# A change to a kernel

A Trainium2 kernel in Tile for eight cores. Each change is traced through the code before it is run; then its result is given, and at the end why.

## The reference

~~~python
import jax, jax.numpy as jnp
from jax import lax
import numpy as np
D_MODEL = 1024
BATCH = 1
SEQ = 1024
DEPTH = 1
CHUNK = 64
N_META = 16
Q_BLOCK = 128
EPS = 1e-6
NEG_INF = -1e30
ROPE_BASE = 10000.0
FOX_HEADS = 8
FOX_HEAD_DIM = D_MODEL // (2 * FOX_HEADS)
FOX_WIDTH = FOX_HEADS * FOX_HEAD_DIM
MLA_HEADS = 8
MLA_NOPE_DIM = 64
MLA_ROPE_DIM = 32
MLA_V_DIM = D_MODEL // (2 * MLA_HEADS)
MLA_Q_RANK = D_MODEL // 4
MLA_KV_RANK = D_MODEL // 8
MLA_QK_DIM = MLA_NOPE_DIM + MLA_ROPE_DIM
MLA_WIDTH = MLA_HEADS * MLA_V_DIM
D_MIX = FOX_WIDTH + MLA_WIDTH
IN_SPLITS = (FOX_WIDTH, FOX_WIDTH, FOX_WIDTH, FOX_HEADS, FOX_WIDTH,
             MLA_Q_RANK, MLA_KV_RANK, MLA_ROPE_DIM, MLA_WIDTH)
D_IN = sum(IN_SPLITS)
kernel_name = "hybrid_fox_mla_parallel_heads"
def _rmsnorm(x, g):
    xf = x.astype(jnp.float32)
    r = lax.rsqrt(jnp.mean(xf * xf, axis=-1, keepdims=True) + EPS)
    return (xf * r * g.astype(jnp.float32)).astype(x.dtype)
def _rope(x, cos, sin):
    half = x.shape[-1] // 2
    x1, x2 = x[..., :half], x[..., half:]
    c, s = cos[None, :, None, :], sin[None, :, None, :]
    return jnp.concatenate([x1 * c - x2 * s, x1 * s + x2 * c], axis=-1)
def _chunk_id(p):
    return jnp.where(p < N_META, 0, 1 + (p - N_META) // CHUNK)
def _chunk_end(p):
    if p < N_META:
        return N_META
    return N_META + ((p - N_META) // CHUNK + 1) * CHUNK
def _block_sweep(q, k, v, scale, key_end, mask_and_bias):
    L = q.shape[1]
    outs = []
    for q0 in range(0, L, Q_BLOCK):
        kend = key_end(q0)
        s = jnp.einsum('bqhd,bkhd->bhqk', q[:, q0:q0 + Q_BLOCK], k[:, :kend]).astype(jnp.float32) * scale
        s = mask_and_bias(s, q0, kend)
        p = jax.nn.softmax(s, axis=-1).astype(v.dtype)
        outs.append(jnp.einsum('bhqk,bkhd->bqhd', p, v[:, :kend]))
    return jnp.concatenate(outs, axis=1)
def _layer(x, norm_pre, norm_post, w_in, b_f, q_norm, w_uq, kv_norm, w_ukv, w_out, cos, sin):
    B, L, _ = x.shape
    h = _rmsnorm(x, norm_pre)
    proj = h @ w_in
    (fq, fk, fv, f_logit, f_gate, c_q, c_kv, k_r, m_gate) = jnp.split(
        proj, np.cumsum(IN_SPLITS)[:-1].tolist(), axis=-1)
    fq = fq.reshape(B, L, FOX_HEADS, FOX_HEAD_DIM)
    fk = fk.reshape(B, L, FOX_HEADS, FOX_HEAD_DIM)
    fv = fv.reshape(B, L, FOX_HEADS, FOX_HEAD_DIM)
    log_f = jax.nn.log_sigmoid((f_logit + b_f).astype(jnp.float32))
    cum = jnp.cumsum(log_f, axis=1).transpose(0, 2, 1)
    def fox_mask_bias(s, q0, kend):
        qpos = q0 + jnp.arange(Q_BLOCK)
        kpos = jnp.arange(kend)
        decay = cum[:, :, q0:q0 + Q_BLOCK, None] - cum[:, :, None, :kend]
        return jnp.where(kpos[None, :] <= qpos[:, None], s + decay, NEG_INF)
    fox = _block_sweep(fq, fk, fv, FOX_HEAD_DIM ** -0.5,
                       lambda q0: q0 + Q_BLOCK, fox_mask_bias)
    fox = fox.reshape(B, L, FOX_WIDTH) * jax.nn.silu(f_gate)
    q = (_rmsnorm(c_q, q_norm) @ w_uq).reshape(B, L, MLA_HEADS, MLA_QK_DIM)
    q = jnp.concatenate([q[..., :MLA_NOPE_DIM], _rope(q[..., MLA_NOPE_DIM:], cos, sin)], axis=-1)
    kv = (_rmsnorm(c_kv, kv_norm) @ w_ukv).reshape(B, L, MLA_HEADS, MLA_NOPE_DIM + MLA_V_DIM)
    k_nope, mv = kv[..., :MLA_NOPE_DIM], kv[..., MLA_NOPE_DIM:]
    k_rope = _rope(k_r[:, :, None, :], cos, sin)
    k = jnp.concatenate([k_nope, jnp.broadcast_to(k_rope, (B, L, MLA_HEADS, MLA_ROPE_DIM))], axis=-1)
    def mla_mask(s, q0, kend):
        cq = _chunk_id(q0 + jnp.arange(Q_BLOCK))
        ck = _chunk_id(jnp.arange(kend))
        return jnp.where(ck[None, :] <= cq[:, None], s, NEG_INF)
    mla = _block_sweep(q, k, mv, MLA_QK_DIM ** -0.5,
                       lambda q0: min(L, _chunk_end(q0 + Q_BLOCK - 1)), mla_mask)
    mla = mla.reshape(B, L, MLA_WIDTH) * jax.nn.silu(m_gate)
    y = jnp.concatenate([fox, mla], axis=-1) @ w_out
    return x + _rmsnorm(y, norm_post)
def setup_float32(seed: int = 0) -> dict:
    key = jax.random.key(0)
    ks = jax.random.split(key, 14)
    n = jax.random.normal
    f32 = jnp.float32
    return {
        "x": n(ks[0], (BATCH, SEQ, D_MODEL), f32),
        "meta": n(ks[1], (N_META, D_MODEL), f32),
        "norm_pre": 1.0 + 0.05 * n(ks[2], (DEPTH, D_MODEL), f32),
        "norm_post": 1.0 + 0.05 * n(ks[3], (DEPTH, D_MODEL), f32),
        "w_in": n(ks[4], (DEPTH, D_MODEL, D_IN), f32) * D_MODEL ** -0.5,
        "b_f": 2.0 + 0.5 * n(ks[5], (DEPTH, FOX_HEADS), f32),
        "q_norm": 1.0 + 0.05 * n(ks[6], (DEPTH, MLA_Q_RANK), f32),
        "w_uq": n(ks[7], (DEPTH, MLA_Q_RANK, MLA_HEADS * MLA_QK_DIM), f32) * MLA_Q_RANK ** -0.5,
        "kv_norm": 1.0 + 0.05 * n(ks[8], (DEPTH, MLA_KV_RANK), f32),
        "w_ukv": n(ks[9], (DEPTH, MLA_KV_RANK, MLA_HEADS * (MLA_NOPE_DIM + MLA_V_DIM)), f32) * MLA_KV_RANK ** -0.5,
        "w_out": n(ks[10], (DEPTH, D_MIX, D_MODEL), f32) * D_MIX ** -0.5,
    }
def reference_float32(x, meta, norm_pre, norm_post, w_in, b_f, q_norm, w_uq, kv_norm, w_ukv, w_out):
    B, S, D = x.shape
    L = S + N_META
    Lp = ((L + Q_BLOCK - 1) // Q_BLOCK) * Q_BLOCK
    h = jnp.concatenate([
        jnp.broadcast_to(meta.astype(x.dtype)[None], (B, N_META, D)),
        x,
        jnp.zeros((B, Lp - L, D), x.dtype)], axis=1)
    pos = jnp.arange(Lp, dtype=jnp.float32)
    inv_freq = ROPE_BASE ** (-jnp.arange(0, MLA_ROPE_DIM, 2, dtype=jnp.float32) / MLA_ROPE_DIM)
    ang = pos[:, None] * inv_freq[None, :]
    cos, sin = jnp.cos(ang).astype(x.dtype), jnp.sin(ang).astype(x.dtype)
    for l in range(DEPTH):
        h = _layer(h, norm_pre[l], norm_post[l], w_in[l], b_f[l], q_norm[l], w_uq[l],
                   kv_norm[l], w_ukv[l], w_out[l], cos, sin)
    return h[:, N_META:N_META + S]
_drawn_inputs = setup_float32
def setup_float32(seed=0):
    import zlib
    import numpy as np
    out = dict(_drawn_inputs(seed))
    spreads = {}
    factors = {'q_norm': 5.054, 'kv_norm': 3.14}
    for name, (base, spread) in spreads.items():
        noise = np.random.default_rng([zlib.crc32(name.encode()), seed]).standard_normal(out[name].shape)
        drawn = base * np.exp(spread * noise) if base else spread * noise
        out[name] = __import__('jax').numpy.asarray(drawn.astype(out[name].dtype))
    for name, factor in factors.items():
        out[name] = (out[name] * factor).astype(out[name].dtype)
    return out
def setup_inputs():
    return {k: jnp.asarray(v).astype(jnp.bfloat16) for k, v in setup_float32(0).items()}
def reference(**inputs):
    out = reference_float32(**{k: v.astype(jnp.float32) for k, v in inputs.items()})
    return jax.tree.map(lambda v: v.astype(jnp.bfloat16), out)
~~~

## The kernel

This version passes the check below. Parts that the changes do not touch are left out, as marked.

~~~python
import numpy as np
import ml_dtypes
from concourse import mybir
import concourse.bass as bass
from concourse.masks import make_identity
BF = mybir.dt.bfloat16
F32 = mybir.dt.float32
A = mybir.AluOpType
AF = mybir.ActivationFunctionType
X = mybir.AxisListType.X
PSUM = bass.MemoryType.PSUM
NEG = -1e30
# ... lines 13 to 15 left out
def _consts():
# ... lines 17 to 25 left out
    cb = np.concatenate([triS, triT, mlaS, mlaT, upper, group, metacol], axis=1).astype(bf)
# ... lines 27 to 29 left out
    rope = np.concatenate([np.cos(ang), np.sin(ang)], axis=1).astype(np.float32)
    return cb, rope
def kernel(tc, ins, outs):
    nc = tc.nc
    cb_np, rope_np = _consts()
    ALL = [list(range(8))]
# ... lines 36 to 38 left out
    with tc.tile_pool(name="sb", bufs=1) as pool, \
            tc.tile_pool(name="rot", bufs=3) as rot, \
            tc.tile_pool(name="pp", bufs=1, space=PSUM) as pp, \
            tc.manual_schedule():
        def bank(tag, bufs, dt=F32, n=512):
            return pp.tile([128, n], dt, name=tag, tag=tag, bufs=bufs)
        def col(ap, n):
            return ap.rearrange("p (k o) -> p k o", o=1).broadcast_to([128, ap.shape[1], n])
        junkw = pool.tile([128, 512], BF, name="junkw")
        nc.vector.memset(junkw[:].bitcast(F32), 0.0)
        xT = pool.tile([128, 8, 1024], BF, name="xT")
# ... lines 50 to 52 left out
        def load_x(t0, t1):
            nc.sync.dma_start_transpose(out=xT[:, :, 128 * t0:128 * t1], in_=x[128 * t0:128 * t1, :])
# ... lines 55 to 59 left out
        dpid = nc.vector.partition_id()
# ... lines 61 to 63 left out
        def load_w(eng, i, dst, off, n=64):
            eng.dma_start(out=dst, in_=w_in[:, :, bass.ds(i * n + off, n)])
# ... lines 66 to 82 left out
        cb = pool.tile([128, 769], BF, name="cb")
        nc.sync.dma_start(out=cb[:], in_=cb_d[:, :])
        triS, triT, mlaS, mlaT = (cb[:, 128 * n:128 * n + 128] for n in range(4))
        bfb = pool.tile([128, 1], BF, name="bfb")
        nc.sync.dma_start(out=bfb[:], in_=ins["b_f"][0:1, bass.ds(pid, 1)].partition_broadcast(128))
        norms = pool.tile([128, 3], BF, name="norms")
        nc.sync.dma_start(out=norms[:, 0:2], in_=ins["q_norm"][0].rearrange("(k p) -> p k", p=128))
        nc.sync.dma_start(out=norms[:, 2:3], in_=ins["kv_norm"][0].rearrange("(k p) -> p k", p=128))
        rope_d = nc.inline_tensor(rope_np)
        rope_own = pool.tile([128, 32], F32, name="rope_own")
        nc.sync.dma_start(out=rope_own[:], in_=rope_d[bass.ds(pid * 128, 128), :])
# ... lines 94 to 100 left out
        nc.sync.dma_start(out=wukv_own[:], in_=ins["w_ukv"][0][:, bass.ds(pid * 128, 128)])
# ... lines 102 to 104 left out
        def late_loads():
# ... lines 106 to 109 left out
            for g in range(4):
                nc.sync.dma_start(out=gpost[32 * g:32 * g + 32, :],
                                  in_=ins["norm_post"][0, 256 * g:256 * g + 256].partition_broadcast(32))
                nc.sync.dma_start(out=xres[32 * g:32 * g + 32, :, :],
                                  in_=xv[bass.ds(pid * 32, 32), :, 256 * g:256 * g + 256])
        eps = pool.tile([128, 1], F32, name="eps")
        nc.vector.memset(eps[:], EPS)
        onec = pool.tile([128, 1], BF, name="onec")
        nc.vector.memset(onec[:], 1.0)
        one32 = pool.tile([128, 1], F32, name="one32")
        nc.vector.memset(one32[:], 1.0)
        ones9 = pool.tile([128, 9], F32, name="ones9")
        nc.vector.memset(ones9[:], 1.0)
        gps0 = pp.tile([128, 8], BF, name="gps0", tag="C", bufs=1)
        nc.tensor.transpose(gps0[:], g8[:], ident_t[0:8, 0:8])
        gpre = pool.tile([128, 8], BF, name="gpre")
        nc.vector.tensor_copy(gpre[:], gps0[:])
        metaG = pool.tile([128, 8, 128], BF, name="metaG")
        pay = pool.tile([128, 8, 322], BF, name="pay")
        qT = pool.tile([128, 1024], BF, name="qT")
        kT = pool.tile([128, 1152], BF, name="kT")
        nc.gpsimd.memset(qT[64:128, :].bitcast(F32), 0.0)
        nc.gpsimd.memset(kT[64:128, :].bitcast(F32), 0.0)
        nc.gpsimd.memset(qT[64:67, :], 1.0)
        nc.gpsimd.memset(kT[96:97, 0:1040], 1.0)
        V = pool.tile([128, 9, 65], BF, name="V")
        nc.gpsimd.memset(V[:, 0:8, 64:65], 1.0)
        ones32 = pool.tile([128, 128], F32, name="ones32")
        nc.gpsimd.memset(ones32[:], 1.0)
        ones32 = ones32[:]
        mcol = {}
        for h in ("fox", "mla"):
            mcol[h] = pool.tile([128, 8, 3], F32, name=f"mcol_{h}")
            nc.gpsimd.memset(mcol[h][:], -3e38)
        kn = pool.tile([128, 8, 97], BF, name="kn")
        nc.gpsimd.memset(kn[:, :, 96:97], 1.0)
        nc.gpsimd.tensor_tensor(metaG[:], xTm[:], col(gpre[:], 128), A.mult)
# ... lines 147 to 164 stand in the diff
        nc.vector.tensor_tensor(wqk[:, :, 64:128], wqk_raw[:, :, 64:128], col(gpre[:], 64), A.mult)
        def fold_wn(c0, c1):
            nc.vector.tensor_tensor(wn[:, :, c0:c1], wn_raw[:, :, c0:c1], col(gpre[:], c1 - c0), A.mult)
        def warm(n, w=512):
            ps = bank("B", 2)
            for _ in range(n):
                nc.tensor.matmul(ps[:, 0:w], lhsT=junkw[:, 0:128], rhs=junkw[:, 0:w], start=True, stop=True)
        r = pool.tile([128, 9], F32, name="r")
# ... lines 173 to 181 stand in the diff
            return xTm[:] if t == 8 else xT[:, :, 128 * t:128 * t + 128]
        def rstd(dst, src, n):
            nc.scalar.activation(dst, src, AF.Ln, bias=eps[:], scale=1.0 / n)
            nc.scalar.activation(dst, dst, AF.Exp, scale=-0.5)
        sqs, qkb, natb = {}, {}, {}
        def square(t):
            sqs[t] = rot.tile([128, 8, 128], BF, name="sq", tag="sq", bufs=5)
            nc.scalar.activation(sqs[t][:], blk(t), AF.Square)
        def qk_mm(t):
            if t % 2 == 0:
                qkb[t] = bank("A", 3)
            ps, src = qkb[t - t % 2], blk(t)
            for k in range(8):
                nc.tensor.matmul(ps[:, 128 * (t % 2):128 * (t % 2) + 128], lhsT=wqk[:, k, :], rhs=src[:, k, :],
                                 start=(k == 0), stop=(k == 7))
        def ss_mm(t):
            for k in range(8):
                nc.tensor.matmul(ssall[:, t:t + 1], lhsT=sqs[t][:, k, :], rhs=onec[:], start=(k == 0), stop=(k == 7))
        def r_of(t0, n):
            rr = r[:, t0:t0 + n]
            rstd(rr, ssall[:, t0:t0 + n], 1024)
            nc.vector.tensor_copy(rh[:, t0:t0 + n], rr)
# ... lines 204 to 210 stand in the diff
                                 start=(k == 0), stop=(k == 7))
        def rb_mm(t0, n):
            rb = bank("C", 1)
            for u in range(n):
                j = t0 + u
                o = rb[:, 128 * u:128 * u + 128]
                nc.tensor.matmul(o, lhsT=rh[:, j:j + 1].to_broadcast([128, 128]), rhs=ident, start=True, stop=False)
                nc.tensor.matmul(o, lhsT=rl[:, j:j + 1].to_broadcast([128, 128]), rhs=ident, start=False, stop=True)
            nc.scalar.copy(rbs[:, 128 * t0:128 * (t0 + n)], rb[:, 0:128 * n])
        def evac(t0, n):
            c0, w, rr = 128 * t0, 128 * n, r[:, t0:t0 + n]
            src = natb[t0][:, 0:193 * n].rearrange("p (b c) -> p b c", b=n)
            zz = z[:, 0:1] if t0 == 8 else z[:, 1 + t0:1 + t0 + n]
# ... lines 224 to 242 stand in the diff
        ncum = pool.tile([128, 9], F32, name="ncum")
        n3 = pool.tile([128, 9, 3], BF, name="n3")
        def logf():
            nc.vector.tensor_scalar(z[:], z[:], bf32[:, 0:1], None, A.add)
            nc.vector.scalar_tensor_tensor(nz[:], z[:], -1.0, z[:], A.mult, A.min)
            nc.scalar.activation(nz[:], nz[:], AF.Exp)
            nc.scalar.activation(nz[:], nz[:], AF.Ln, bias=one32[:])
            nc.vector.scalar_tensor_tensor(lf[:], z[:], 0.0, nz[:], A.min, A.subtract)
            nc.vector.tensor_tensor(lf[:, 0:1], lf[:, 0:1], mcolmask, A.mult)
            nc.vector.memset(pre[:, 0:1], 0.0)
            nc.vector.tensor_tensor_scan(pre[:, 1:9], ones9[:, 0:8], lf[:, 0:8], 0.0, A.mult, A.add)
        def cum_mm():
          cps = bank("C", 1)
          nc.tensor.matmul(cps[:, 0:9], lhsT=upper, rhs=lf[:], start=True, stop=False)
          nc.tensor.matmul(cps[:, 0:9], lhsT=ones32, rhs=pre[:], start=False, stop=True)
          nc.vector.tensor_scalar(ncum[:], cps[:, 0:9], -1.0, None, A.mult)
          nc.vector.tensor_tensor(ncum[:, 0:1], ncum[:, 0:1], mcolmask, A.mult)
          for s in range(3):
              nc.vector.tensor_copy(n3[:, :, s], ncum[:])
              if s < 2:
                  nc.vector.tensor_tensor(ncum[:], ncum[:], n3[:, :, s], A.subtract)
# ... lines 264 to 270 stand in the diff
                nn = 128 * len(tiles)
                if c == 0:
                    nc.scalar.copy(kT[64:67, 512 * c:512 * c + nn], cr[0:3, 0:nn])
                else:
                    nc.vector.tensor_copy(kT[64:67, 512 * c:512 * c + nn], cr[0:3, 0:nn])
        ownG = pool.tile([128, 8, 128], BF, name="ownG")
        rown = pool.tile([128, 1], F32, name="rown")
        qn = pool.tile([128, 8, 96], BF, name="qn")
        rp = pool.tile([128, 8, 64], F32, name="rp")
        e = pool.tile([128, 8, 322], BF, name="e")
        def rope(dst, src, tab, nh, scl, eng=None):
            eng = eng or nc.vector
            c = tab[:, 0:16].rearrange("p (o f) -> p o f", o=1).broadcast_to([128, nh, 16])
            s = tab[:, 16:32].rearrange("p (o f) -> p o f", o=1).broadcast_to([128, nh, 16])
            tmp = rot.tile([128, nh, 64], F32, name="rp", tag=f"rp{nh}", bufs=2)
            for o, (xs, t) in enumerate((((0, 16), c), ((16, 32), s), ((0, 16), s), ((16, 32), c))):
                if scl is None:
                    eng.tensor_tensor(tmp[:, :, 16 * o:16 * o + 16], src[:, :, xs[0]:xs[1]], t, A.mult)
                else:
                    eng.scalar_tensor_tensor(tmp[:, :, 16 * o:16 * o + 16], src[:, :, xs[0]:xs[1]], scl, t, A.mult, A.mult)
            eng.tensor_tensor(dst[:, :, 0:16], tmp[:, :, 0:16], tmp[:, :, 16:32], A.subtract)
            eng.tensor_tensor(dst[:, :, 16:32], tmp[:, :, 32:48], tmp[:, :, 48:64], A.add)
        latb = {}
        ro, rm = rown[:], r[:, 8:9]
        cl = pool.tile([128, 416], BF, name="cl")
        clm = pool.tile([128, 160], BF, name="clm")
        junk = pool.tile([128, 256], F32, name="junk")
        s2 = pool.tile([128, 3], F32, name="s2")
# ... lines 299 to 317 stand in the diff
            tp = bank("B", 2, BF, 1024)
# ... lines 319 to 327 stand in the diff
                 rope_meta[:], 1, None, nc.gpsimd)
        def mla_q(n):
            qp = bank("A", 3)
            for k in range(2):
# ... lines 332 to 345 stand in the diff
            nc.scalar.activation(knm[:, 0:64], kvm[:, 0:64], AF.Copy, scale=rs2[:, 2:3])
            nc.scalar.activation(Vm[:, 0:64], kvm[:, 64:128], AF.Copy, scale=rs2[:, 2:3])
        def mla_tk():
            tk = bank("B", 2, BF, 1024)
            for hh in range(8):
                nc.tensor.transpose(tk[0:97, 128 * hh:128 * hh + 128], kn[:, hh, :], ident)
            nc.scalar.copy(pay[0:97, :, 128:256], tk[0:97, :].rearrange("p (h c) -> p h c", h=8))
        def mla_tm():
            tm = bank("C", 1, BF, 1024)
            nc.tensor.transpose(tm[0:97, 0:128], knm[:], ident)
            nc.scalar.copy(kTm[0:97, :], tm[0:97, 0:128])
        def mla_tq():
            tq = bank("B", 2, BF, 1024)
            for hh in range(8):
                nc.tensor.transpose(tq[0:96, 128 * hh:128 * hh + 128], qn[:, hh, :], ident)
            nc.vector.tensor_copy(pay[0:96, :, 0:128], tq[0:96, :].rearrange("p (h c) -> p h c", h=8))
        def mla_send():
            with tc.collective(replica_groups=ALL, shared_outs=[e[:]], sems=1) as cc:
                (s0,) = cc.sems
                inc = cc.remote_dma_broadcast_einops(e[:], pay[:], remote_sem=s0, rearrange="R P S F -> S P R F")
                cc.wait_inc(s0, inc, acquire=[e[:]])
        def q_of(h, i, rows):
            return qT[0:rows, 128 * i:128 * i + 128] if h == "fox" else e[0:rows, i, 0:128]
        def k_of(h, j, rows):
            if h == "fox":
                return kT[0:rows, 128 * j:128 * j + 128]
            return kTm[0:rows, :] if j == 8 else e[0:rows, j, 128:256]
        def v_of(h, j):
            if h == "fox":
                return V[:, j, :]
            return Vm[:] if j == 8 else e[:, j, 256:321]
        def kspan(h, j0, j1, rows):
            if h == "fox":
                return kT[0:rows, 128 * j0:128 * j1].rearrange("p (j c) -> p j c", c=128)
            return e[0:rows, j0:j1, 128:256]
        def max_meta(h):
            ps = bank("B", 2)
            for i in range(8):
                nc.tensor.matmul(ps[:, 16 * i:16 * i + 16], lhsT=q_of(h, i, 128), rhs=k_of(h, 8, 128)[:, 0:16],
                                 start=True, stop=True)
            nc.vector.tensor_reduce(mcol[h][:, :, 2], ps[:, 0:128].rearrange("p (i c) -> p i c", i=8), axis=X, op=A.max)
        def max_block(h, i):
            for c in range(i // 4 + 1):
                j0, j1 = 4 * c, min(i + 1, 4 * c + 4)
                n = 128 * (j1 - j0)
                ps = bank("B", 2)
                last = j1 == i + 1
                nc.tensor.matmul(ps[:, 0:n], lhsT=q_of(h, i, 128), rhs=kspan(h, j0, j1, 128), start=True, stop=not last)
# ... lines 394 to 417 stand in the diff
        def finish_block(h, i):
            O = Obank.pop((h, i))
# ... lines 420 to 426 stand in the diff
                if j == 8:
                    Obank[h, i] = bank("O", 2)[:, 0:65]
                nc.tensor.matmul(Obank[h, i], lhsT=P[:, 128 * u:128 * u + 128], rhs=v_of(h, j),
                                 start=(j == 8), stop=(j == i))
                if j == i:
                    finish_block(h, i)
        def soft_group(grp):
            ps = bank("A", 3)
            for u, (h, i, j) in enumerate(grp):
                o = ps[:, 128 * u:128 * u + 128]
                diag = j == i
                nc.tensor.matmul(o, lhsT=k_of(h, j, 128), rhs=q_of(h, i, 128), start=True, stop=not diag)
                if diag:
                    nc.tensor.matmul(o, lhsT=ident, rhs=triT if h == "fox" else mlaT, start=False, stop=True)
            P = rot.tile([128, 512], BF, name="P", tag="P", bufs=4)
            n = 128 * len(grp)
            nc.scalar.activation(P[:, 0:n], ps[:, 0:n], AF.Exp, scale=1.0 if grp[0][0] == "fox" else 96.0 ** -0.5)
            pend.append((P, grp))
            if len(pend) > 2:
                flush()
        def groups(h, i0, i1):
            tiles = [(h, i, j) for i in range(i0, i1) for j in [8] + list(range(i + 1))]
            return [tiles[n:n + 4] for n in range(0, len(tiles), 4)]
        yw = outs[0][0]
        def piece(p):
            tp2 = bank("B", 2, BF, 1024)
            for u in range(2):
                nc.tensor.transpose(tp2[:, 128 * u:128 * u + 128], mix[:, 2 * p + u, :], ident)
            mt = rot.tile([128, 8, 32], BF, name="mt", tag="mt", bufs=2)
            nc.vector.tensor_copy(mt[:].rearrange("p s f -> p (s f)"), tp2[:, 0:256])
            em = rot.tile([128, 8, 32], BF, name="em", tag="em", bufs=2)
            with tc.collective(replica_groups=ALL, shared_outs=[em[:]], sems=1) as cc:
                (s0,) = cc.sems
                inc = cc.remote_dma_broadcast_einops(em[:], mt[:], remote_sem=s0, rearrange="R P S F -> S P R F")
                cc.wait_inc(s0, inc, acquire=[em[:]])
            return em
        def outproj(p, em):
            yp = bank("A", 3)
            for rr_ in range(8):
                for g in range(4):
                    nc.tensor.matmul(yp[32 * g:32 * g + 32, 0:256], lhsT=em[:, rr_, :], rhs=wout[:, rr_, 256 * g:256 * g + 256],
                                     start=(rr_ == 0), stop=(rr_ == 7), tile_position=(0, 32 * g))
            js = rot.tile([128, 256], F32, name="js", tag="js", bufs=2)
            s1 = rot.tile([128, 1], F32, name="s1", tag="s1", bufs=2)
            nc.scalar.activation(js[:], yp[:, 0:256], AF.Square, accum_out=s1[:])
            gps = bank("C", 1)
            nc.tensor.matmul(gps[:, 0:1], lhsT=group, rhs=s1[:], start=True, stop=True)
            r1 = rot.tile([128, 1], F32, name="r1", tag="r1", bufs=2)
            rstd(r1[:], gps[:, 0:1], 1024)
            t1 = rot.tile([128, 256], F32, name="t1", tag="t1", bufs=2)
            nc.vector.scalar_tensor_tensor(t1[:], yp[:, 0:256], r1[:, 0:1], gpost[:], A.mult, A.mult)
            yo = rot.tile([128, 256], BF, name="yo", tag="yo", bufs=2)
            nc.vector.tensor_tensor(yo[:], t1[:], xres[:, p, :], A.add)
            yg = rot.tile([128, 8, 256], BF, name="yg", tag="yg", bufs=2)
            with tc.collective(replica_groups=ALL, shared_outs=[yg[:]], sems=1) as cc:
                (s0,) = cc.sems
                inc = cc.remote_dma_broadcast_einops(yg[:], yo[:], remote_sem=s0, repeat="R p f -> S p R f")
                cc.wait_inc(s0, inc, acquire=[yg[:]])
            for g in range(4):
                dst = yw[256 * p:256 * p + 256, 256 * g:256 * g + 256].rearrange("(r t) f -> t r f", r=8)
                nc.sync.dma_start(out=dst, in_=yg[32 * g:32 * g + 32, :, :])
        warm(8)
        square(0)
        qk_mm(0)
        warm(2)
        square(1)
        qk_mm(1)
        ss_mm(0)
# ... lines 495 to 615 stand in the diff
        outproj(2, ems[2])
        outproj(3, ems[3])
~~~

## The check

Each version is built for the chip and then run in the instruction-level simulator with its race detector on. The run must end, and the outputs must be finite and agree with the reference within bounds. A version can fail by a data race, a semaphore race, a deadlock, NaN or inf, wrong values, a read of memory that it has not written, or a refusal by the build. The simulator fills memory that was never written with NaN and refuses most reads of bytes that still belong to an earlier tile. Tile gives a tile its slot at its first write; tiles of one tag take their slots in the order in which the code first writes them, while other ready work may be reordered; a deadlock over slots is found when the kernel is built.

## Change 1, to the kernel above

~~~diff
--- before.py
+++ after.py
@@ -147,18 +147,19 @@
         nc.gpsimd.memset(pay[:].bitcast(F32), 0.0)
         nc.gpsimd.memset(pay[:, :, 320:321], 1.0)
         upper_t = pool.tile([128, 257], F32, name="upper_t")
-        nc.gpsimd.tensor_copy(upper_t[:], cb[:, 512:769])
         upper, group, mcolmask = upper_t[:, 0:128], upper_t[:, 128:256], upper_t[:, 256:257]
         knm = pool.tile([128, 97], BF, name="knm")
         Vm = pool.tile([128, 65], BF, name="Vm")
         kTm = pool.tile([128, 128], BF, name="kTm")
         nc.gpsimd.memset(kTm[:].bitcast(F32), 0.0)
-        for dst in (V[:, 8, 64:65], knm[:, 96:97], Vm[:, 64:65]):
-            nc.gpsimd.tensor_copy(dst, mcolmask)
         norm32 = pool.tile([128, 3], F32, name="norm32")
-        nc.gpsimd.tensor_copy(norm32[:], norms[:])
         bf32 = pool.tile([128, 1], F32, name="bf32")
-        nc.gpsimd.tensor_copy(bf32[:], bfb[:])
+        def late_setup():
+            nc.gpsimd.tensor_copy(upper_t[:], cb[:, 512:769])
+            for dst in (V[:, 8, 64:65], knm[:, 96:97], Vm[:, 64:65]):
+                nc.gpsimd.tensor_copy(dst, mcolmask)
+            nc.gpsimd.tensor_copy(norm32[:], norms[:])
+            nc.gpsimd.tensor_copy(bf32[:], bfb[:])
         wn = pool.tile([128, 8, 193], BF, name="wn")
         wqk = pool.tile([128, 8, 128], BF, name="wqk")
         nc.vector.scalar_tensor_tensor(wqk[:, :, 0:64], wqk_raw[:, :, 0:64], 0.125, col(gpre[:], 64), A.mult, A.mult)
@@ -173,9 +174,6 @@
         rh = pool.tile([128, 9], BF, name="rh")
         rl = pool.tile([128, 9], BF, name="rl")
         z = pool.tile([128, 9], F32, name="z")
-        gates = pool.tile([128, 8, 128], F32, name="gates")
-        gE = pool.tile([128, 8, 128], F32, name="gE")
-        gs = pool.tile([128, 8, 128], BF, name="gs")
         rbs = pool.tile([128, 1152], F32, name="rbs")
         ssall = bank("O", 2)
         def blk(t):
@@ -204,7 +202,7 @@
             nc.vector.tensor_tensor(rl[:, t0:t0 + n], rr, rh[:, t0:t0 + n], A.subtract)
         def nat_mm(t):
             if t % 2 == 0:
-                natb[t] = bank("B", 2)
+                natb[t] = bank("O", 2) if t == 8 else bank("B", 2)
             ps, src = natb[t - t % 2], blk(t)
             for k in range(8):
                 nc.tensor.matmul(ps[:, 193 * (t % 2):193 * (t % 2) + 193], lhsT=src[:, k, :], rhs=wn[:, k, :],
@@ -224,19 +222,22 @@
             nc.vector.tensor_tensor(zz, src[:, :, 192], rr, A.mult)
             nc.vector.tensor_tensor(V[:, t0:t0 + n, 0:64], src[:, :, 0:64], col(rr, 64), A.mult)
             if t0 < 8:
-                nc.vector.tensor_tensor(gates[:, t0:t0 + n, :], src[:, :, 64:192], col(rr, 128), A.mult)
+                nc.vector.tensor_tensor(gates[t0 // 4][:, t0 % 4:t0 % 4 + n, :], src[:, :, 64:192], col(rr, 128), A.mult)
         def evac_qk(t0, n):
             c0, w = 128 * t0, 128 * n
             if t0 < 8:
                 nc.vector.tensor_tensor(qT[0:64, c0:c0 + w], qkb[t0][0:64, 0:w], rbs[0:64, c0:c0 + w], A.mult)
             nc.vector.tensor_tensor(kT[0:64, c0:c0 + w], qkb[t0][64:128, 0:w], rbs[64:128, c0:c0 + w], A.mult)
-        def silu(t0, n):
-            gh = gE[:, t0:t0 + n, :]
-            nc.gpsimd.tensor_scalar(gh, gates[:, t0:t0 + n, :], -1.0, 80.0, A.mult, A.min)
-            nc.scalar.activation(gh, gh, AF.Exp)
-            nc.scalar.activation(gh, gh, AF.Ln, bias=one32[:])
-            nc.scalar.activation(gh, gh, AF.Exp, scale=-1.0)
-            nc.gpsimd.tensor_tensor(gs[:, t0:t0 + n, :], gates[:, t0:t0 + n, :], gh, A.mult)
+        gates = [pool.tile([128, 4, 128], F32, name=f"gates{h}") for h in range(2)]
+        gE = [pool.tile([128, 4, 128], F32, name=f"gE{h}") for h in range(2)]
+        gs = [pool.tile([128, 4, 128], BF, name=f"gs{h}") for h in range(2)]
+        def silu_a(h):
+            nc.gpsimd.tensor_scalar(gE[h][:], gates[h][:], -1.0, 80.0, A.mult, A.min)
+        def silu_b(h):
+            nc.scalar.activation(gE[h][:], gE[h][:], AF.Exp)
+            nc.scalar.activation(gE[h][:], gE[h][:], AF.Ln, bias=one32[:])
+            nc.scalar.activation(gE[h][:], gE[h][:], AF.Exp, scale=-1.0)
+            nc.gpsimd.tensor_tensor(gs[h][:], gates[h][:], gE[h][:], A.mult)
         nz = pool.tile([128, 9], F32, name="nz")
         lf = pool.tile([128, 9], F32, name="lf")
         pre = pool.tile([128, 9], F32, name="pre")
@@ -264,7 +265,7 @@
         def cum_rows():
             for c in range(3):
                 tiles = range(4 * c, min(9, 4 * c + 4))
-                cr = bank("C", 1)
+                cr = bank("B", 2) if c < 2 else bank("C", 1)
                 for u, j in enumerate(tiles):
                     src = 0 if j == 8 else j + 1
                     nc.tensor.matmul(cr[0:3, 128 * u:128 * u + 128], lhsT=n3[:, src, :], rhs=ident, start=True, stop=True)
@@ -299,19 +300,20 @@
         rs2 = pool.tile([128, 3], F32, name="rs2")
         cT = pool.tile([128, 512], BF, name="cT")
         kr1 = pool.tile([128, 1, 32], BF, name="kr1")
+        qr = pool.tile([128, 8, 32], F32, name="qr")
         def mla_lat():
             nc.vector.tensor_copy(rown[:], r[:, bass.ds(dpid, 1)])
             lat = bank("A", 3)
             for k in range(8):
                 nc.tensor.matmul(lat[:, 0:416], lhsT=ownG[:, k, :], rhs=wlat[:, k, :], start=(k == 0), stop=(k == 7))
-            latm = bank("A", 3)
+            latm = bank("O", 2)
             for k in range(8):
                 nc.tensor.matmul(latm[:, 0:160], lhsT=metaG[:, k, :], rhs=wlat[:, k, 256:416], start=(k == 0), stop=(k == 7))
             nc.vector.tensor_scalar(cl[:], lat[:, 0:416], ro, None, A.mult)
             nc.vector.tensor_scalar(clm[:], latm[:, 0:160], rm, None, A.mult)
-            nc.scalar.activation(junk[:], lat[:, 0:256], AF.Square, scale=ro, accum_out=s2[:, 0:1])
-            nc.scalar.activation(junk[:, 0:128], lat[:, 256:384], AF.Square, scale=ro, accum_out=s2[:, 1:2])
-            nc.scalar.activation(junk[:, 0:128], latm[:, 0:128], AF.Square, scale=rm, accum_out=s2[:, 2:3])
+            nc.scalar.activation(junk[:], cl[:, 0:256], AF.Square, accum_out=s2[:, 0:1])
+            nc.scalar.activation(junk[:, 0:128], cl[:, 256:384], AF.Square, accum_out=s2[:, 1:2])
+            nc.scalar.activation(junk[:, 0:128], clm[:, 0:128], AF.Square, accum_out=s2[:, 2:3])
             rstd(rs2[:, 0:1], s2[:, 0:1], 256)
             rstd(rs2[:, 1:3], s2[:, 1:3], 128)
         def mla_tp():
@@ -319,9 +321,9 @@
             for n in range(3):
                 nc.tensor.transpose(tp[:, 128 * n:128 * n + 128], cl[:, 128 * n:128 * n + 128], ident)
             nc.tensor.transpose(tp[:, 384:512], clm[:, 0:128], ident)
-            nc.scalar.activation(cT[:, 0:128], tp[:, 0:128], AF.Copy, scale=norm32[:, 0:1])
+            nc.vector.tensor_scalar(cT[:, 0:128], tp[:, 0:128], norm32[:, 0:1], None, A.mult)
             nc.vector.tensor_scalar(cT[:, 128:256], tp[:, 128:256], norm32[:, 1:2], None, A.mult)
-            nc.scalar.activation(cT[:, 256:512], tp[:, 256:512], AF.Copy, scale=norm32[:, 2:3])
+            nc.vector.tensor_scalar(cT[:, 256:512], tp[:, 256:512], norm32[:, 2:3], None, A.mult)
             rope(kr1[:], cl[:, 384:416].rearrange("p (o f) -> p o f", o=1), rope_own[:], 1, None, nc.gpsimd)
             nc.gpsimd.tensor_copy(kn[:, :, 64:96], kr1[:].broadcast_to([128, 8, 32]))
             rope(knm[:, 64:96].rearrange("p (o f) -> p o f", o=1), clm[:, 128:160].rearrange("p (o f) -> p o f", o=1),
@@ -332,14 +334,20 @@
                 nc.tensor.matmul(qp[:, 0:384], lhsT=cT[:, 128 * k:128 * k + 128], rhs=wuq[:, k, 384 * n:384 * n + 384],
                                  start=(k == 0), stop=(k == 1))
             v = qp[:, 0:384].rearrange("p (h c) -> p h c", h=4)
+            nc.scalar.activation(qr[:, 4 * n:4 * n + 4, :], v[:, :, 64:96], AF.Copy, scale=rs2[:, 0:1])
             nc.scalar.activation(qn[:, 4 * n:4 * n + 4, 0:64], v[:, :, 0:64], AF.Copy, scale=rs2[:, 0:1])
-            rope(qn[:, 4 * n:4 * n + 4, 64:96], v[:, :, 64:96], rope_own[:], 4, rs2[:, 0:1])
+            if n == 1:
+                rope(qn[:, :, 64:96], qr[:], rope_own[:], 8, None)
         def mla_kv(n):
             kvp = bank("A", 3)
             nc.tensor.matmul(kvp[:], lhsT=cT[:, 256:384], rhs=wukv[:, 512 * n:512 * n + 512], start=True, stop=True)
             v = kvp[:].rearrange("p (h c) -> p h c", h=4)
-            nc.vector.tensor_scalar(kn[:, 4 * n:4 * n + 4, 0:64], v[:, :, 0:64], rs2[:, 1:2], None, A.mult)
-            nc.scalar.activation(pay[:, 4 * n:4 * n + 4, 256:320], v[:, :, 64:128], AF.Copy, scale=rs2[:, 1:2])
+            if n == 0:
+                nc.scalar.activation(kn[:, 0:4, 0:64], v[:, :, 0:64], AF.Copy, scale=rs2[:, 1:2])
+                nc.scalar.activation(pay[:, 0:4, 256:320], v[:, :, 64:128], AF.Copy, scale=rs2[:, 1:2])
+            else:
+                nc.vector.tensor_scalar(kn[:, 4:8, 0:64], v[:, :, 0:64], rs2[:, 1:2], None, A.mult)
+                nc.vector.tensor_scalar(pay[:, 4:8, 256:320], v[:, :, 64:128], rs2[:, 1:2], None, A.mult)
         def mla_kvm():
             kvm = bank("C", 1)
             nc.tensor.matmul(kvm[:, 0:128], lhsT=cT[:, 384:512], rhs=wukv_own[:], start=True, stop=True)
@@ -394,24 +402,23 @@
                 if last:
                     nc.tensor.matmul(ps[:, n - 128:n], lhsT=ident, rhs=triS if h == "fox" else mlaS, start=False, stop=True)
                 nc.vector.tensor_reduce(mcol[h][:, i, c:c + 1], ps[:, 0:n], axis=X, op=A.max)
-            if i % 4 == 3:
-                half = i // 4
-                m1 = rot.tile([128, 4], F32, name="m1", tag="m1")
-                nc.vector.tensor_reduce(m1[:], mcol[h][:, 4 * half:4 * half + 4, :], axis=X, op=A.max)
-                mb = rot.tile([128, 4], BF, name="mb", tag="mb")
+            if i % 2:
+                m1 = rot.tile([128, 2], F32, name="m1", tag="m1")
+                nc.vector.tensor_reduce(m1[:], mcol[h][:, i - 1:i + 1, :], axis=X, op=A.max)
+                mb = rot.tile([128, 2], BF, name="mb", tag="mb")
                 nc.vector.tensor_scalar(mb[:], m1[:], -1.0, None, A.mult)
-                mbs[h, half] = mb
+                mbs[h, i // 2] = mb
         mbs = {}
-        def max_rows(h, half):
-            mb = mbs[h, half]
+        def max_rows(h, p):
+            mb = mbs[h, p]
             ps = bank("C", 1)
-            for u in range(4):
+            for u in range(2):
                 nc.tensor.matmul(ps[:, 128 * u:128 * u + 128], lhsT=mb[:, u:u + 1].to_broadcast([128, 128]), rhs=ident,
                                  start=True, stop=True)
             if h == "fox":
-                nc.scalar.copy(qT[96:97, 512 * half:512 * half + 512], ps[96:97, :])
+                nc.scalar.copy(qT[96:97, 256 * p:256 * p + 256], ps[96:97, 0:256])
             else:
-                nc.scalar.copy(e[96:97, 4 * half:4 * half + 4, 0:128], ps[96:97, :].rearrange("p (j c) -> p j c", c=128))
+                nc.scalar.copy(e[96:97, 2 * p:2 * p + 2, 0:128], ps[96:97, 0:256].rearrange("p (j c) -> p j c", c=128))
         mix = pool.tile([128, 8, 128], BF, name="mix")
         Obank = {}
         pend = []
@@ -420,7 +427,7 @@
             rc = rot.tile([128, 1], F32, name="rc", tag="rc")
             nc.vector.reciprocal(rc[:], O[:, 64:65])
             o0 = 0 if h == "fox" else 64
-            nc.vector.scalar_tensor_tensor(mix[:, i, o0:o0 + 64], O[:, 0:64], rc[:, 0:1], gs[:, i, o0:o0 + 64], A.mult, A.mult)
+            nc.vector.scalar_tensor_tensor(mix[:, i, o0:o0 + 64], O[:, 0:64], rc[:, 0:1], gs[i // 4][:, i % 4, o0:o0 + 64], A.mult, A.mult)
         def flush():
             P, grp = pend.pop(0)
             for u, (h, i, j) in enumerate(grp):
@@ -495,121 +502,113 @@
         ss_mm(1)
         fold_wn(0, 64)
         fold_wn(64, 128)
+        warm(2)
+        square(2)
         r_of(0, 2)
-        warm(3)
-        square(2)
         qk_mm(2)
         fold_wn(128, 193)
         nat_mm(0)
         nat_mm(1)
         rb_mm(0, 2)
         square(3)
-        square(8)
         qk_mm(3)
         ss_mm(2)
+        square(8)
         evac(0, 2)
         evac_qk(0, 2)
         ss_mm(3)
-        ss_mm(8)
         r_of(2, 2)
-        nc.vector.tensor_tensor(ownG[:], xT[:, :, bass.ds(dpid * 128, 128)], col(gpre[:], 128), A.mult)
         square(4)
-        square(5)
         nat_mm(2)
         nat_mm(3)
+        ss_mm(8)
         rb_mm(2, 2)
+        square(5)
+        r_of(8, 1)
+        evac(2, 2)
+        evac_qk(2, 2)
+        silu_a(0)
+        square(6)
+        nc.vector.tensor_tensor(ownG[:], xT[:, :, bass.ds(dpid * 128, 128)], col(gpre[:], 128), A.mult)
+        square(7)
+        nat_mm(8)
+        qk_mm(8)
         qk_mm(4)
         qk_mm(5)
         ss_mm(4)
         ss_mm(5)
-        square(6)
-        square(7)
-        r_of(8, 1)
-        evac(2, 2)
-        evac_qk(2, 2)
-        r_of(4, 2)
+        rb_mm(8, 1)
+        evac(8, 1)
+        evac_qk(8, 1)
+        ss_mm(6)
+        ss_mm(7)
+        r_of(4, 4)
+        mla_lat()
         nat_mm(4)
         nat_mm(5)
-        rb_mm(4, 2)
-        ss_mm(6)
-        ss_mm(7)
-        r_of(6, 2)
+        rb_mm(4, 4)
+        late_setup()
+        mla_tp()
+        silu_b(0)
         evac(4, 2)
         evac_qk(4, 2)
-        mla_lat()
         nat_mm(6)
         nat_mm(7)
-        mla_tp()
-        nat_mm(8)
         evac(6, 2)
-        evac(8, 1)
         logf()
-        rb_mm(6, 2)
-        rb_mm(8, 1)
+        silu_a(1)
         qk_mm(6)
+        mla_q(0)
+        mla_q(1)
         qk_mm(7)
         evac_qk(6, 2)
-        mla_q(0)
-        mla_q(1)
         cum_mm()
-        qk_mm(8)
-        evac_qk(8, 1)
         mla_kv(0)
         mla_kv(1)
+        mla_kvm()
         cum_rows()
-        mla_kvm()
         mla_tk()
         mla_tm()
         max_meta("fox")
+        max_block("fox", 0)
+        max_block("fox", 1)
         mla_tq()
         mla_send()
         late_loads()
-        for i in range(4):
-            max_block("fox", i)
-        silu(0, 4)
-        max_block("fox", 4)
+        max_block("fox", 2)
+        max_block("fox", 3)
         max_rows("fox", 0)
-        max_block("fox", 5)
-        fg = groups("fox", 0, 4)
-        soft_group(fg[0])
-        max_block("fox", 6)
-        soft_group(fg[1])
-        max_block("fox", 7)
-        soft_group(fg[2])
-        silu(4, 4)
-        soft_group(fg[3])
-        max_rows("fox", 1)
-        fg = groups("fox", 4, 8)
-        for n, g in enumerate(fg):
-            soft_group(g)
-            if n == 1:
+        silu_b(1)
+        ems = {}
+        todo = []
+        for step in range(8):
+            h, p = ("fox", "mla")[step // 4], step % 4
+            todo += [(h, i, j) for i in (2 * p, 2 * p + 1) for j in [8] + list(range(i + 1))]
+            grps = []
+            while len(todo) >= 4:
+                grps.append(todo[:4])
+                todo = todo[4:]
+            blocks = []
+            if step + 2 < 8:
+                h2, p2 = ("fox", "mla")[(step + 2) // 4], (step + 2) % 4
+                blocks = [(h2, 2 * p2), (h2, 2 * p2 + 1)]
+            if step == 2:
                 max_meta("mla")
-            if 1 < n < 6:
-                max_block("mla", n - 2)
-        max_block("mla", 4)
-        max_rows("mla", 0)
-        max_block("mla", 5)
-        mg = groups("mla", 0, 4)
-        soft_group(mg[0])
-        max_block("mla", 6)
-        soft_group(mg[1])
-        max_block("mla", 7)
-        soft_group(mg[2])
-        soft_group(mg[3])
-        max_rows("mla", 1)
-        ems = {}
-        mg = groups("mla", 4, 8)
-        for n, g in enumerate(mg):
-            soft_group(g)
-            if n == 1:
-                ems[0] = piece(0)
-            if n == 2:
-                ems[1] = piece(1)
-            if n == 3:
-                outproj(0, ems[0])
-            if n == 5:
-                ems[2] = piece(2)
-                outproj(1, ems[1])
+            for n in range(max(len(grps), len(blocks) + 1)):
+                if n < len(grps):
+                    soft_group(grps[n])
+                if n == 0 and step + 1 < 8:
+                    max_rows(("fox", "mla")[(step + 1) // 4], (step + 1) % 4)
+                if n > 0 and n - 1 < len(blocks):
+                    max_block(*blocks[n - 1])
+                if step == 5 and n == 2:
+                    ems[0] = piece(0)
+                if step == 6 and n == 2:
+                    ems[1] = piece(1)
+                    outproj(0, ems[0])
+                if step == 7 and n == 2:
+                    ems[2] = piece(2)
+                    outproj(1, ems[1])
         while pend:
             flush()
         ems[3] = piece(3)
~~~

### Trace

1. Hunks, in order.
 - Set-up hunk: GpSimd copies into `upper_t`, `V[:, 8, 64:65]`, `knm`, `Vm`, `norm32` and `bf32` move into `late_setup()`.
 - `gates`, `gE` and `gs` become two [128, 4, 128] tiles each.
 - `nat_mm(8)` takes tag O instead of B.
 - `silu` splits into `silu_a(h)` and `silu_b(h)`.
 - `cum_rows`: c = 0, 1 take tag B, c = 2 takes C.
 - `mla_lat`: `latm` moves to O; the squares read `cl` and `clm`.
 - `mla_tp`: two scalings move to VectorE.
 - `mla_q`: adds `qr` and one rope over 8 heads, tag `rp8`. `mla_kv` splits by n.
 - `max_block` and `max_rows` work per pair of blocks; `m1` and `mb` are [128, 2].
 - `finish_block` indexes `gs[i // 4][:, i % 4]`.
 - Main sequence: reordered; the attention part becomes an 8-step loop with `todo`, `grps`, `blocks`, and `piece` at fixed steps.

2. `late_setup()`: are its targets read earlier? It stands before `mla_tp()`, the first reader of `norm32`. `logf()` (`bf32`, `mcolmask`), `cum_mm()` (`upper`), `mla_kvm` and `mla_tm` come later. `V[:, 8, :]` is first used in `flush`. Inside it, `upper_t` is copied before `mcolmask` is read. Closed by the position of the call.

3. Gates. `evac(0,2)` and `evac(2,2)` write `gates[0]` slices 0:2 and 2:4, then `silu_a(0)` reads it. `evac(4,2)` and `evac(6,2)` fill `gates[1]`, then `silu_a(1)`. `silu_b(0)` and `silu_b(1)` both stand before the step loop, so `gs[0]` and `gs[1]` precede every `finish_block`. All GpSimd operands are SBUF, which the Trainium skill requires because GpSimd has no PSUM access. Name lookup inside `evac` happens at call time, after the lists exist. Closed.

4. Tag O, two slots. `ssall` holds one from `ss_mm(0)` to its last read in `r_of(4, 4)`. `natb[8]` takes the other, and `evac(8, 1)` reads it before `mla_lat()`. `latm` is first written after both reads, so a slot is free. `latm` is read into `clm` before any `Obank`. No cycle.

5. Tag A, three slots. Live tiles: `qkb[0]`, `qkb[2]`, then `qkb[8]` and `qkb[4]` after `evac_qk(0,2)` and `evac_qk(2,2)`. `lat` comes after `evac_qk(8,1)`. At `qk_mm(6)`, `qkb[4]` has been evacuated and `lat` has been read; `qkb[6]`, `qp` and `qp` make three. `mla_kv` reuses released `qp` slots. Does splitting `qk_mm(6)` from `qk_mm(7)` harm the shared bank? The first group is finished before the second group's `start`, and the Trainium skill says the clear touches bits, not data. Closed.

6. Tag B, two slots. `natb[4]` and `tp` are live together; `tp` is read in `mla_tp`, and `evac(4,2)` comes before `nat_mm(6)`. `cum_rows` c = 0 and 1 use B when `natb[6]` has already been evacuated. Tag C: `rb_mm(4, 4)` is 512 columns of fp32, exactly one bank; `cps`, `kvm` and `cr` follow in turn, each read before the next. Closed.

7. MLA operands. `r` columns 0:4, 8 and 4:8 are written before `rown` is read at a dynamic column, and `ownG` precedes `mla_lat`. Since `cl` already carries the factor `ro`, dropping `scale=ro` is right up to bf16 rounding. `qr` has both halves at n = 1, is already scaled by `rs2`, and the rope runs with `scl` None on 8 heads. `mla_kv` covers heads 0:4 and 4:8 for both `kn` and `pay`. SBUF growth is about 1 KiB for `qr` plus 2 KiB for `rp8` over `rp4`; the total cannot be formed, as allocations are left out. No fault.

8. Max rows. Before the loop: blocks 0 to 3 of fox, then `max_rows("fox", 0)`. In step s, blocks of step s+2 are made and the rows of step s+1 are written at n = 0. Hence `mbs[h, p]` exists one step before use, and at most two `mb` tiles wait in three slots. `max_meta("mla")` runs at step 2 before the first mla block, and before row 96 of `e` is altered at step 3. Closed.

9. Loop groups by hand.
 - Step 0: 2+3 = 5 tiles, 1 group, 1 left.
 - Step 1: 9+1 = 10, 2 groups, 2 left.
 - Step 2: 13+2 = 15, 3 groups, 3 left.
 - Step 3: 17+3 = 20, 5 groups, 0 left.
 No group mixes fox with mla, so the Exp scale is right. Steps 4 to 7 repeat 1, 2, 3, 5 groups with the same carries.

10. Are both mla blocks of a piece finished when `piece` reads `mix`? `soft_group` flushes only on `if len(pend) > 2:`, so two groups stay pending. Step 4's only group G4 is (0,8), (0,0), (1,8), (1,0), and tile (1,1) is carried over. Step 5's first group G5a is (1,1), (2,8), (2,0), (2,1); the second, G5b, is (2,2), (3,8), (3,0), (3,1).
 After step 4, `pend` is [last fox group, G4]. G5a flushes the fox group, leaving [G4, G5a]. G5b flushes G4, leaving [G5a, G5b].

11. At step 5 there are 2 groups and 2 blocks, so the trips are n = 0, 1, 2. At n = 2 no group remains, `max_block` for mla block 7 runs, and `ems[0] = piece(0)` follows. Flushing G4 finished mla block 0. Block 1 is finished only when its j = 1 tile is processed in G5a, which is still in `pend`.
 `piece(0)` transposes `mix[:, 0, :]` and `mix[:, 1, :]`. The only printed writer of columns 64:128 of `mix[:, 1, :]` is `finish_block("mla", 1)`, written later in the program. `mix` has no memset, and its allocation is followed at once by `Obank = {}`. The later write becomes a write after the read, so no dependency can repair this.

12. Other pieces. Step 6, n = 2: G6a has been flushed, and it holds the carried (3,2) and (3,3), so `piece(1)` is complete. Step 7, n = 2: G7a has been flushed, holding the three carried tiles of block 5, so `piece(2)` is complete. `piece(3)` follows the full drain. Only `piece(0)` is one flush early.

13. Effect: 64 columns of `mix` block 1 were never written when the PE transpose reads them. `mix` is in a pool with one buffer and has no earlier contents under that name, so the bytes are the simulator's NaN fill. Unless a check stops them first, they would go through `mt`, the broadcast and `outproj(0)` into the outputs.

14. Weighing: the buffer, slot and value questions close. The early `piece(0)` is fixed by program order on every schedule. Its first event is the read of unwritten `mix` bytes, with NaN as the consequence downstream. The forecast is a failure by an unwritten read, and NaN is the nearest alternative naming.

Verdict before the run: it reads memory that it has not written, or goes out of bounds (chance of passing: 3 in 100).

### Result

The version produced NaN or inf.

~~~text
concourse.bass_interp.WorkerFailure: Worker process crashed during simulation: 1 (exit code 1), 2 (exit code 1), 3 (exit code 1), 4 (exit code 1), 5 (exit code 1), 6 (exit code 1), 7 (exit code 1), 8 (exit code 1)
Worker 1 raised bass_rust.NonfiniteError: B_1097 has 8192 nan elements, 25%
(The other workers' errors are in this exception's `raised`, and on stderr.)
~~~

## Trying a fix

Steps 10 and 11 found this fault. `B_1097` is a tag-B tile, `tp2` of `piece(0)`: the unwritten channels 64:128 of `mix[:, 1, :]` give 64 × 128 = 8192 NaN, 25% of the 128 × 256 elements copied to `mt`. `piece(0)` must follow G5a's flush.

~~~diff
--- before.py
+++ after.py
@@ -602,5 +602,5 @@
                 if n > 0 and n - 1 < len(blocks):
                     max_block(*blocks[n - 1])
-                if step == 5 and n == 2:
+                if step == 6 and n == 0:
                     ems[0] = piece(0)
                 if step == 6 and n == 2:
~~~

At step 6, n = 0, `soft_group` makes `pend` three long and flushes G5a, whose first tile (1, 1) finishes mla block 1. `piece(0)` then reads a written `mix`, still before `piece(1)` and `outproj(0)` at n = 2. Step 6 has no `max_block`, and `em` and `mt` keep their order in two slots each. The remaining risk is a second fault in the pieces or `outproj`, which the NaN may have hidden. Chance of passing: 90 in 100.

The patched version passed the check.

The pass confirms that `piece(0)` at step 6, n = 0, reads finished blocks, and shows no second fault in the later pieces or `outproj`; it was not run on a chip. The patch cures the fault. It gives up the earlier send: fewer groups now stand between `piece(0)` and `outproj(0)`. By the code (not run), one `flush()` before `piece(0)` at step 5 would also finish block 1. The message does not name `tp2`: the tag of `B_1097`, its count of NaN and the pass of a patch that moves only `piece(0)` all point to it.

## Why change 1 failed

The deciding rule is Tile's: accesses to the same bytes that depend on each other keep the order in which the program writes them, so a later write cannot feed an earlier read.

Before the change, `mg = groups("mla", 0, 4)` was handed out whole, with no tile carried into the next list. `piece(0)` stood at n = 1 of the second list, where only that list's first two groups were still pending, so mla blocks 0 to 3 were all finished.

On a chip the harm is real by the code (not run): stale SBUF bytes would be broadcast in place of that attention block and reach the outputs.

The trace in hindsight. The cause was reached. Steps 10 and 11 decided it, by counting the two pending groups and finding (1,1) unflushed. The group counts 1, 2, 3, 5 and carries 1, 2, 3, 0 of step 9 hold on a recount.

Step 14 is false in "a failure by an unwritten read": the check reported a `NonfiniteError`, a NaN. Step 13 had already named the NaN fill.

The failing run stopped at the first piece. The patched version leaves `piece(1)` and `piece(2)` where they were and passed, which agrees with step 12. Step 7 could not form the SBUF total because allocations are left out; the build reached simulation, which settles that doubt.

To carry over. When a send is placed at a fixed step of a software-pipelined loop with delayed flushes and carried tiles, list which groups are still pending at that step and confirm that every block it reads has been finished.
